# A change to a kernel

A Trainium2 kernel in raw Bass for eight cores. Each change is traced through the code before it is run; then its result is given, and at the end why.

## The inputs

From the reference program:

~~~python
D_MODEL = 1024
BATCH = 1
SEQ = 512
DEPTH = 2
N_EVEN = (DEPTH + 1) // 2
N_ODD = DEPTH // 2
D_FF = 2816
MIX_WIDTH = D_MODEL
ATTN_WIDTH = MIX_WIDTH // 2
DIFF_HEADS = 4
DIFF_HEAD_DIM = ATTN_WIDTH // (2 * DIFF_HEADS)
DIFF_V_DIM = 2 * DIFF_HEAD_DIM
POOL_WIDTH = MIX_WIDTH - ATTN_WIDTH
POOL_GROUPS = 4
POOL_GROUP_DIM = POOL_WIDTH // POOL_GROUPS
POOL_WINDOWS = (2, 4, 8, 16)
EVEN_IN = 3 * ATTN_WIDTH + POOL_WIDTH
CONV_WIDTH = 3
CONV_DIM = D_MODEL
Q_BLOCK = 128
EPS = 1e-6
kernel_name = "hybrid_diffattn_pool_shortconv_macaron"
_drawn_inputs = setup_inputs
def setup_inputs(seed: int = 0) -> dict:
    key = jax.random.key(seed)
    ks = iter(jax.random.split(key, 32))
    f32 = jnp.float32
    def nrm(shape, fan_in):
        return jax.random.normal(next(ks), shape, f32) * (fan_in ** -0.5)
    def gain(shape):
        return jnp.ones(shape, f32) + 0.05 * jax.random.normal(next(ks), shape, f32)
    return {
        "x": jax.random.normal(next(ks), (BATCH, SEQ, D_MODEL), f32),
        "ffn1_norm": gain((DEPTH, D_MODEL)),
        "ffn1_w_gate": nrm((DEPTH, D_MODEL, D_FF), D_MODEL),
        "ffn1_w_up": nrm((DEPTH, D_MODEL, D_FF), D_MODEL),
        "ffn1_w_down": nrm((DEPTH, D_FF, D_MODEL), D_FF),
        "ffn2_norm": gain((DEPTH, D_MODEL)),
        "ffn2_w_gate": nrm((DEPTH, D_MODEL, D_FF), D_MODEL),
        "ffn2_w_up": nrm((DEPTH, D_MODEL, D_FF), D_MODEL),
        "ffn2_w_down": nrm((DEPTH, D_FF, D_MODEL), D_FF),
        "mix_norm": gain((DEPTH, D_MODEL)),
        "even_w_in": nrm((N_EVEN, D_MODEL, EVEN_IN), D_MODEL),
        "even_w_out": nrm((N_EVEN, MIX_WIDTH, D_MODEL), MIX_WIDTH),
        "q_gain": gain((N_EVEN, DIFF_HEAD_DIM)),
        "k_gain": gain((N_EVEN, DIFF_HEAD_DIM)),
        "subln_gain": gain((N_EVEN, DIFF_V_DIM)),
        "lambda_q1": 0.1 * jax.random.normal(next(ks), (N_EVEN, DIFF_HEAD_DIM), f32),
        "lambda_k1": 0.1 * jax.random.normal(next(ks), (N_EVEN, DIFF_HEAD_DIM), f32),
        "lambda_q2": 0.1 * jax.random.normal(next(ks), (N_EVEN, DIFF_HEAD_DIM), f32),
        "lambda_k2": 0.1 * jax.random.normal(next(ks), (N_EVEN, DIFF_HEAD_DIM), f32),
        "w_pool": nrm((N_EVEN, POOL_GROUPS, POOL_GROUP_DIM, POOL_GROUP_DIM), POOL_GROUP_DIM),
        "pool_scale": gain((N_EVEN, POOL_WIDTH)),
        "odd_w_in": nrm((N_ODD, D_MODEL, 3 * CONV_DIM), D_MODEL),
        "conv_w": nrm((N_ODD, CONV_WIDTH, CONV_DIM), CONV_WIDTH),
        "odd_w_out": nrm((N_ODD, CONV_DIM, D_MODEL), CONV_DIM),
    }
def setup_inputs(seed=0):
    import zlib
    import numpy as np
    out = dict(_drawn_inputs(seed))
    spreads = {}
    factors = {'lambda_k2': 3.644}
    for name, (base, spread) in spreads.items():
        noise = np.random.default_rng([zlib.crc32(name.encode()), seed]).standard_normal(out[name].shape)
        drawn = base * np.exp(spread * noise) if base else spread * noise
        out[name] = __import__('jax').numpy.asarray(drawn.astype(out[name].dtype))
    for name, factor in factors.items():
        out[name] = (out[name] * factor).astype(out[name].dtype)
    return out
~~~

## The kernel

This version passes the check below. Parts that the changes do not touch are left out, as marked.

~~~python
from contextlib import ExitStack
import numpy as np
from concourse import mybir
F32 = mybir.dt.float32
F32R = mybir.dt.float32r
ALU = mybir.AluOpType
ACT = mybir.ActivationFunctionType
AX_X = mybir.AxisListType.X
CORES = 8
P = 128
D = 1024
T = 512
FF = 2816
NB = D // P
TB = T // P
FT = FF // P
GROUPS = (4, 3, 3, 3, 3, 3, 3)
HEADS = 4
HD = 64
WINDOWS = (2, 4, 8, 16)
CONV = 3
EPS = 1e-6
X_BLOCKS = (0, 1, 2, 4, 6, 8)
LAM_INIT = 0.8 - 0.6
MASKED = -1e30
OWN = T // CORES
ROWS = OWN + CONV - 1
POOL_ROWS = ROWS + max(WINDOWS) - 1
UNIT = 8 * P
CHUNK = 512
HALVES = D // CHUNK
HALF_NB = NB // 2
CHUNKS = [(c, min(CHUNK, FF - c)) for c in range(0, FF, CHUNK)]
RAW = 20
GX_SLOTS = 8
X_SLOTS = 2
EXTRA = GX_SLOTS + X_SLOTS
SPLIT = 4
MORE_SPLIT = 3
LAG = 2
LEAD = 3
PAIR_LEAD = 5
LAST_LEAD = 7
FFN_UNITS = 3 * D * FF // (P * UNIT)
U_GU = [3 * sum(GROUPS[:q]) for q in range(len(GROUPS))]
U_DOWN = [u + 2 * tiles for u, tiles in zip(U_GU, GROUPS)]
U_K = FFN_UNITS
U_Q = U_K + 4
U_V = U_Q + 4
U_U = U_V + 4
U_EVEN_OUT = U_U + 4
U_FFN = [U_EVEN_OUT + 8, U_EVEN_OUT + 8 + FFN_UNITS]
U_ODD = U_FFN[1] + FFN_UNITS
U_ODD_OUT = U_ODD + 24
U_FFN.append(U_ODD_OUT + 8)
ODD_ORDER = (("c", 0), ("h", 0), ("c", 1), ("h", 1), ("b", 0), ("b", 1))
ODD_END = {which: U_ODD + 4 * (i + 1) for i, which in enumerate(ODD_ORDER)}
ODD_END["c", 0] += 2
UNITS = U_FFN[2] + FFN_UNITS
FFN_GU = 2 * NB * FF // UNIT
FFN_DOWN = FFN_UNITS - FFN_GU
FIRST_EXTRA = U_U + RAW
BEFORE_X = 10
FIRST_MORE = U_EVEN_OUT + 4
MORE_OVER_H = 2
WHOLE = {U_EVEN_OUT, U_EVEN_OUT + 1}
WHOLE |= {U_FFN[2] + u for u in (1, 3, 4, 9, 17, 25, 33)}
N_NORMS = 6
COL_CONV = N_NORMS * NB
COL_PSCALE = COL_CONV + CONV * NB
COL_QGAIN = COL_PSCALE + HEADS
COL_KGAIN, COL_SUB, N_COLS = COL_QGAIN + 1, COL_QGAIN + 2, COL_QGAIN + 3
TURN_NORM = (2, 3, 4, 5)
FIRST_TILES = 2
FIRST_KS = ((0, 1), (2, 3), (4, 5), (6, 7))
WARM = 14
GATE_BANKS = (0, 2)
DOWN_BANKS = (4, 5, 6, 7)
SPREAD_BANK = 7
SUMS_AT, SPREAD_AT = 0, NB - 2
KV_BANK, Q_BANK, STAT_BANK, U_BANK = 0, 4, 5, 7
X_OWN_BANK = 6
KT_BANKS = (6, 7)
QT_BANK = 4
SCORE_BANK = 4
POOL_BANK = 7
WT_BANKS = (6, 6, 3, 3)
O_BANKS, OT_BANKS = (0, 2), (1, 3)
EVEN_OUT = ((0, 4), (0, 6), (1, 4), (0, 0), (1, 0), (0, 2), (1, 6), (1, 2))
PAIR_HEADS = 2
TURN_BANKS = (4, 5)
RES_BANKS = (6, 7)
ODD_BANKS = ((0, 1, 2), (6, 7, 3))
ZT_BANK, BT_BANK = 4, 5
FACTOR_BANK = 3
def tile_bank(t):
    return (*GATE_BANKS, DOWN_BANKS[0])[t] if t <= FIRST_TILES else GATE_BANKS[(t - FIRST_TILES - 1) % 2]
def tile_end(t, u, kinds):
    return u + kinds if t >= FIRST_TILES else len(FIRST_KS)
def down_order(tiles):
    early = range(len(DOWN_BANKS))
    return ([(m, k) for m in early for k in range(tiles - 1)] + [(m, tiles - 1) for m in early]
            + [(m, k) for m in range(len(DOWN_BANKS), NB) for k in range(tiles)])
def stream_plan():
    units = []
    def tile(name, layer, col):
        units.append([(name, layer, k, col, P) for k in range(NB)])
    def rows(name, layer, k, nk, col, width=CHUNK):
        units.append([(name, layer, k + j, col, width) for j in range(nk)])
    def chunk(name, layer, col, width=CHUNK, ks=(0, NB)):
        nk = UNIT // width
        for k in range(ks[0], ks[1], nk):
            rows(name, layer, k, nk, col, width)
    def ffn(which, layer):
        gate, up, down = (f"{which}_w_{kind}" for kind in ("gate", "up", "down"))
        for ks in ((0, HALF_NB), (HALF_NB, NB)):
            chunk(gate, layer, 0, CHUNK, ks)
            chunk(up, layer, 0, CHUNK, ks)
        for col, width in CHUNKS[1:]:
            chunk(gate, layer, col, width)
            chunk(up, layer, col, width)
        for n in range(HALVES):
            chunk(down, layer, n * CHUNK, CHUNK, (0, FT))
    def out_projection(name, order):
        for ks in order:
            for n in range(HALVES):
                chunk(name, 0, n * CHUNK, CHUNK, ks)
    for q, n in enumerate(GROUPS):
        first = sum(GROUPS[:q])
        if q == 0:
            for ks in FIRST_KS:
                units.append([(f"ffn1_w_{kind}", 0, k, t * P, P)
                              for k in ks for t in range(FIRST_TILES) for kind in ("gate", "up")])
        for t in range(max(first, FIRST_TILES), first + n):
            for kind in ("gate", "up"):
                tile(f"ffn1_w_{kind}", 0, t * P)
        tiles = [("ffn1_w_down", 0, first + k, m * P, P) for m, k in down_order(n)]
        for i in range(0, len(tiles), UNIT // P):
            units.append(tiles[i:i + UNIT // P])
    for col in (1, 0, 2, 3):
        chunk("even_w_in", 0, col * CHUNK)
    for n, k in EVEN_OUT:
        rows("even_w_out", 0, k, 2, n * CHUNK)
    ffn("ffn2", 0)
    ffn("ffn1", 1)
    for which, half in ODD_ORDER:
        col = "bch".index(which) * D + half * CHUNK
        if (which, half) == ("c", 0):
            for ks in ((0, HALF_NB), (HALF_NB, NB)):
                chunk("odd_w_in", 0, col, CHUNK, ks)
                chunk("odd_w_in", 0, col + D, CHUNK, ks)
        elif (which, half) != ("h", 0):
            chunk("odd_w_in", 0, col)
    out_projection("odd_w_out", ((0, HALF_NB), (HALF_NB, NB)))
    ffn("ffn2", 1)
    return units
def raw_slots():
    slots, uses, before = [], [], []
    last, count = {}, {}
    oldest = [u % RAW for u in sorted(range(FIRST_EXTRA, FIRST_EXTRA + RAW), key=lambda u: u + 3 * (u - RAW in WHOLE))]
    ring = []
    for i in range(GX_SLOTS // 2):
        ring += [RAW + 2 * i, RAW + 2 * i + 1, oldest[i]]
    ring += oldest[GX_SLOTS // 2:BEFORE_X] + [RAW + GX_SLOTS + i for i in range(X_SLOTS)] + oldest[BEFORE_X:]
    for u in range(UNITS):
        slot = u % RAW if u < FIRST_EXTRA else ring[(u - FIRST_EXTRA) % len(ring)]
        slots.append(slot)
        uses.append(count.get(slot, 0))
        before.append(last.get(slot))
        count[slot] = count.get(slot, 0) + 1
        last[slot] = u
    return slots, uses, before
def split_slots():
    slots, before, counts, last = [], [], [], {}
    count, first = 0, None
    for u in range(UNITS):
        if u in WHOLE:
            slots.append(None)
            before.append(None)
        else:
            if u < FIRST_MORE:
                slot = count % SPLIT
            else:
                first = count if first is None else first
                at = (count - first) % (SPLIT + MORE_SPLIT)
                slot = SPLIT + MORE_SPLIT - 1 - at if at < MORE_SPLIT else (first + at - MORE_SPLIT) % SPLIT
            slots.append(slot)
            before.append(last.get(slot))
            last[slot] = u
            count += 1
        counts.append(count)
    return slots, before, counts
def build(nc, x_in, stream, params, w_pool, lambdas, mask_in, windows_in, ident_in, pairs_in, halo_in, out):
    raw_slot, raw_use, slot_before = raw_slots()
    split_slot, split_before, split_count = split_slots()
    with ExitStack() as ctx:
        def sb(name, shape, dt=F32):
            return ctx.enter_context(nc.sbuf_tensor(name, shape, dt))
        def sem(name):
            return ctx.enter_context(nc.semaphore(name))
        with ExitStack() as later:
            def second_part(name, shape, dt=F32):
                return later.enter_context(nc.sbuf_tensor(name, shape, dt))
            raw_more = second_part("raw_more", [P, EXTRA, UNIT])
            split_more = second_part("split_more", [P, MORE_SPLIT, 2, UNIT], F32R)
        gx = sb("gx", [P, NB, 2, T], F32R)
        with ExitStack() as over_x:
            values = over_x.enter_context(nc.sbuf_tensor("values", [P, TB, T], F32))
            probs = over_x.enter_context(nc.sbuf_tensor("probs", [ROWS, 2, 2, T], F32))
        x = sb("x", [P, NB, T])
        with ExitStack() as over_h:
            def attention(name, shape):
                return over_h.enter_context(nc.sbuf_tensor(name, shape, F32))
            qk_tok = attention("qk_tok", [P, TB + 1, T])
            qk_square = attention("qk_square", [P, 2, T])
            qT = attention("qT", [P, HEADS, ROWS])
        h = sb("h", [P, GROUPS[0], 2, T], F32R)
        raw = sb("raw", [P, RAW, UNIT])
        whi = sb("whi", [P, SPLIT, UNIT], F32R)
        wlo = sb("wlo", [P, SPLIT, UNIT], F32R)
        with nc.sbuf_tensor("hs", [P, FT, 2, ROWS], F32R) as hs:
            pass
        with nc.sbuf_tensor("hs_pairs", [P, FT, 2, OWN], F32R) as hs_pairs:
            pass
        with nc.sbuf_tensor("kT", [P, HEADS, T], F32) as kT:
            pass
        R = sb("R", [P, T])
        acc = sb("acc", [P, T])
        gbuf = sb("gbuf", [P, T])
        ubuf = sb("ubuf", [P, T])
        squares = sb("squares", [P, 2, T])
        with nc.sbuf_tensor("gs_pairs", [P, NB, 2, OWN], F32R) as gs_pairs:
            pass
        with nc.sbuf_tensor("wT", [P, HEADS, TB, ROWS], F32) as wT:
            pass
        gs = sb("gs", [P, NB, 2, ROWS], F32R)
        with nc.sbuf_tensor("pool_w", [P, HEADS, P], F32) as pool_w:
            pass
        ys = sb("ys", [P, NB, 2, ROWS], F32R)
        g32 = sb("g32", [P, NB, ROWS])
        x_tok = sb("x_tok", [ROWS, D])
        with ExitStack() as over_tok:
            over_tok.enter_context(nc.sbuf_tensor("other_tok", [P, 3, CHUNK], F32))
            gx_own = over_tok.enter_context(nc.sbuf_tensor("gx_own", [P, NB, 2, POOL_ROWS], F32R))
        act_tok = sb("act_tok", [P, 2, CHUNK])
        hid_tok = sb("hid_tok", [P, 2, CHUNK])
        square_tok = sb("square_tok", [P, 2, CHUNK])
        u_tok = hid_tok[0:POOL_ROWS, 0, :]
        mask = act_tok[0:ROWS, 0, :]
        windows = act_tok[0:POOL_ROWS, 1, 0:HEADS * ROWS].rearrange("p (a n) -> p a n", n=ROWS)
        pairs = sb("pairs", [P, OWN])
        repeat = sb("repeat", [OWN, P])
        ident = sb("ident", [P, P])
        ones = sb("ones", [P, P])
        halo = sb("halo", [P, 1])
        cols = sb("cols", [P, N_COLS])
        ms4, Rc = (sb(n, [P, TB]) for n in ("ms4", "Rc"))
        qk_ss, qk_ms, qk_rs = (sb(n, [P, TB + 1, 2 * HEADS]) for n in ("qk_ss", "qk_ms", "qk_rs"))
        o_ss, o_ms, o_rs = (sb(n, [ROWS, HEADS]) for n in ("o_ss", "o_ms", "o_rs"))
        ss, ms1, R2 = (sb(n, [ROWS, w]) for n, w in (("ss", 2), ("ms1", 1), ("R2", 1)))
        R2_pairs = sb("R2_pairs", [P, 1])
        warm = sb("warm", [P, 1])
        minus_half = sb("minus_half", [P, 2 * HEADS])
        mx, nbias, sums, rec = (sb(n, [ROWS, 2, 2]) for n in ("mx", "nbias", "sums", "rec"))
        lam_rows = sb("lam_rows", [ROWS, 4, HD])
        lam_prod = sb("lam_prod", [ROWS, 2, HD])
        lam_sum = sb("lam_sum", [ROWS, 2])
        lam_exp = sb("lam_exp", [ROWS, 2])
        lam_pair = sb("lam_pair", [ROWS, 2])
        sub_gain = sb("sub_gain", [P, 1])
        zb = sb("zb", [P, HALVES, HALF_NB, ROWS])
        ps = ctx.enter_context(nc.psum_tensor("ps", [P, 8, T], F32))
        raw_in = [sem(f"raw_in{i}") for i in range(RAW + EXTRA)]
        x_in_done = [sem(f"x_in{i}") for i in range(len(X_BLOCKS) - 1)]
        first_half, hi_first, lo_first = (sem(n) for n in ("first_half", "hi_first", "lo_first"))
        cols_in, consts_in, stored = (sem(n) for n in ("cols_in", "consts_in", "stored"))
        (consts, hi_done, lo_done, w_used, xhi_done, sq_done, acc_zero, sq_added, gx_ready,
         norm_spread, norm_ms, norm_root, norm_diagonal, norm_ps, norm_ready, gate_scaled, up_scaled,
         silu_done, h_new, hhi_done,
         h_ready, down_ps, x_new, gx_own_ready, kv_ps) = (sem(n) for n in (
             "consts hi_done lo_done w_used xhi_done sq_done acc_zero sq_added gx_ready "
             "norm_spread norm_ms norm_root norm_diagonal norm_ps norm_ready gate_scaled up_scaled "
             "silu_done h_new hhi_done "
             "h_ready down_ps x_new gx_own_ready kv_ps").split())
        (lam_sum_ready, lam_exp_ready, norm_stats, rc_ms, rc_ready, qk_squared, qk_summed, qk_factors,
         qk_normed, x_own_ps, x_own_ready, u_taken, kT_ps, kT_ready, qT_ps, qT_ready, v_ready,
         scores_ready, bias_ready, exp_done, probs_ready, wT_ps, wT_ready, o_ps, o_squared, o_summed, o_factors,
         o_normed, oT_ps, y_hi, y_ready, pooled_ps, pooled_ready, pool_ps, pool_scaled, pool_hi,
         pool_ready) = (sem(n) for n in (
             "lam_sum_ready lam_exp_ready norm_stats rc_ms rc_ready qk_squared qk_summed qk_factors "
             "qk_normed x_own_ps x_own_ready u_taken kT_ps kT_ready qT_ps qT_ready v_ready "
             "scores_ready bias_ready exp_done probs_ready wT_ps wT_ready o_ps o_squared o_summed o_factors "
             "o_normed oT_ps y_hi y_ready pooled_ps pooled_ready pool_ps pool_scaled pool_hi "
             "pool_ready").split())
        (tok_new, tok_squared, tok_norm, xT_ps, g32_new, ghi_done, gs_ready, tok_silu,
         hid_new, hidT_ps, hs_hi, hs_ready, c_taken, z_new, b_taken, zT_ps, bT_ps, z_taken, conv_new, conv_hi,
         conv_ready, factor_ps, factor_ready, pair_gate, pair_up, pair_ps, pair_silu, pair_new, pair_hi,
         pair_ready, pair_low, step, pool_step) = (sem(n) for n in (
             "tok_new tok_squared tok_norm xT_ps g32_new ghi_done gs_ready tok_silu "
             "hid_new hidT_ps hs_hi hs_ready c_taken z_new b_taken zT_ps bT_ps z_taken conv_new conv_hi "
             "conv_ready factor_ps factor_ready pair_gate pair_up pair_ps pair_silu pair_new pair_hi "
             "pair_ready pair_low step pool_step").split())
        def raw_unit(u):
            slot = raw_slot[u]
            return raw[:, slot, :] if slot < RAW else raw_more[:, slot - RAW, :]
        def split_unit(u):
            slot = split_slot[u]
            if slot < SPLIT:
                return whi[:, slot, :], wlo[:, slot, :]
            return split_more[:, slot - SPLIT, 0, :], split_more[:, slot - SPLIT, 1, :]
        def splittable(u, used):
            return u < UNITS and (split_before[u] is None or split_before[u] < used)
        def down_last(q, m):
            i = down_order(GROUPS[q]).index((m, GROUPS[q] - 1))
            return U_DOWN[q] + i // (UNIT // P), i % (UNIT // P) == UNIT // P - 1
        def down_count(q, m):
            blocks = [(g, b) for g in range(q + 1) for b in range(NB) if g < q or b <= m]
            return sum(not down_last(g, b)[1] for g, b in blocks)
        def hidden_count(f, c):
            return len(CHUNKS) * f + c + 1
        def up_end(f, c):
            return U_FFN[f] + sum(2 * NB * width // UNIT for _, width in CHUNKS[:c + 1])
        def gate_end(f, c):
            return up_end(f, c) - (NB * CHUNKS[c][1] // UNIT if c else HALF_NB * CHUNK // UNIT)
        def turn_end(s, n):
            if s in (0, 3):
                return (U_EVEN_OUT, U_ODD_OUT)[s // 3] + 6 + 2 * n
            return U_FFN[{1: 0, 2: 1, 4: 2}[s]] + FFN_GU + (n + 1) * FFN_DOWN // HALVES
        def xT(n):
            return ps[:, TURN_BANKS[n], 0:HALF_NB * ROWS].rearrange("p (k n) -> p k n", n=ROWS)
        def spread(columns, width):
            return columns.unsqueeze(2).to_broadcast([P, columns.shape[1], width])
        block = ctx.enter_context(nc.Block())
        @block.sync
        def _(sp):
            def load(u):
                if slot_before[u] in WHOLE:
                    sp.wait_ge(w_used, slot_before[u] + 1)
                elif slot_before[u] is not None:
                    sp.wait_ge(lo_done, split_count[slot_before[u]])
                elif RAW <= raw_slot[u] < RAW + GX_SLOTS:
                    sp.wait_ge(w_used, U_V + (raw_slot[u] - RAW) // 2 + 1)
                elif raw_slot[u] == RAW + GX_SLOTS:
                    sp.wait_ge(o_ps, HEADS)
                sp.dma_start(raw_unit(u), stream[u]).then_inc(raw_in[raw_slot[u]], 16)
            def x_blocks(i):
                own = slice(X_BLOCKS[i], X_BLOCKS[i + 1])
                sp.dma_start(x[:, own, :], x_in[:, own, :]).then_inc(x_in_done[i], 16)
            sp.dma_start(raw_unit(0)[:, 0:CHUNK], stream[0, :, 0:CHUNK]).then_inc(first_half, 16)
            sp.dma_start(raw_unit(0)[:, CHUNK:], stream[0, :, CHUNK:]).then_inc(raw_in[raw_slot[0]], 16)
            x_blocks(1)
            for u in range(1, len(FIRST_KS)):
                load(u)
                x_blocks(u + 1)
            for dst, src in ((lam_rows[:, :, :], lambdas), (ident[:, :], ident_in), (mask, mask_in),
                             (windows, windows_in), (pool_w[:, :, :], w_pool), (halo[:, :], halo_in),
                             (pairs[:, :], pairs_in[:, 0:OWN]), (repeat[:, :], pairs_in[0:OWN, OWN:])):
                sp.dma_start(dst, src).then_inc(consts_in, 16)
            for u in range(4, UNITS):
                load(u)
            for n in range(HALVES):
                sp.wait_ge(tok_new, 2 * 4 + n + 1)
                sp.dma_start(out[:, n * CHUNK:(n + 1) * CHUNK],
                             x_tok[0:OWN, n * CHUNK:(n + 1) * CHUNK]).then_inc(stored, 16)
            sp.wait_ge(stored, 16 * HALVES)
        N_CONSTS = 8 * 16
        @block.gpsimd
        def _(pool):
            pool.memset(ones[:, :], 1.0).then_inc(consts, 1)
            pool.memset(minus_half[:, :], -0.5).then_inc(consts, 1)
            pool.wait_ge(consts, 2)
            for r in range(2):
                if r:
                    pool.wait_ge(norm_ms, 1)
                    pool.tensor_tensor(Rc[:, :], ms4[:, :], minus_half[:, 0:TB], ALU.pow).then_inc(norm_root, 1)
                pool.memset(acc[:, :], 0.0).then_inc(acc_zero, 1)
                pool.wait_ge(acc_zero, r + 1)
                for m in range(NB):
                    pool.wait_ge(sq_done, NB * r + m + 1)
                    pool.tensor_tensor(acc[:, :], acc[:, :], squares[:, m % 2, :],
                                       ALU.add).then_inc(sq_added, 1)
                    pool.wait_ge(sq_added, NB * r + m + 1)
            steps = [0]
            def then(instruction):
                steps[0] += 1
                instruction.then_inc(pool_step, 1)
                pool.wait_ge(pool_step, steps[0])
            def inverse_root(r, mean, total, count, power):
                then(pool.tensor_scalar(mean, total, 1.0 / count, EPS, ALU.mult, ALU.add))
                return pool.tensor_tensor(r, mean, power, ALU.pow)
            pool.wait_ge(rc_ms, 1)
            pool.tensor_tensor(Rc[:, :], ms4[:, :], minus_half[:, 0:TB], ALU.pow).then_inc(rc_ready, 1)
            for i in range(TB + 1):
                rows = P if i < TB else ROWS
                pool.wait_ge(qk_summed, i + 1)
                inverse_root(qk_rs[0:rows, i, :], qk_ms[0:rows, i, :], qk_ss[0:rows, i, :], HD,
                             minus_half[0:rows, :]).then_inc(qk_factors, 1)
            for i in range(HEADS // PAIR_HEADS):
                own = slice(i * PAIR_HEADS, (i + 1) * PAIR_HEADS)
                pool.wait_ge(o_summed, i + 1)
                inverse_root(o_rs[:, own], o_ms[:, own], o_ss[:, own], P,
                             minus_half[0:ROWS, 0:PAIR_HEADS]).then_inc(o_factors, 1)
            for s in range(len(TURN_NORM)):
                pool.wait_ge(tok_squared, 2 * s + 2)
                then(pool.tensor_tensor(ms1[:, :], ss[:, 0:1], ss[:, 1:2], ALU.add))
                inverse_root(R2[:, :], ms1[:, :], ms1[:, :], D, minus_half[0:ROWS, 0:1]).then_inc(tok_norm, 1)
        @block.tensor
        def _(pe):
            def wait_unit(u):
                if u in WHOLE:
                    pe.wait_ge(raw_in[raw_slot[u]], 16 * (raw_use[u] + 1))
                else:
                    pe.wait_ge(lo_done, split_count[u])
            def whole_product(dst, k, rows, u, i, width, begin, end):
                return pe.matmul(dst, g32[:, k, 0:rows], raw_unit(u)[:, i * width:(i + 1) * width], start=begin, stop=end)
            def tile_product(dst, u, i, moving_hi, moving_lo, begin, end):
                hi, lo = (w[:, i * P:(i + 1) * P] for w in split_unit(u))
                pe.matmul(dst, hi, moving_hi, start=begin, stop=False)
                pe.matmul(dst, hi, moving_lo, start=False, stop=False)
                return pe.matmul(dst, lo, moving_hi, start=False, stop=end)
            def row_product(dst, tokens_hi, tokens_lo, u, i, width, begin, end):
                hi, lo = (w[:, i * width:(i + 1) * width] for w in split_unit(u))
                pe.matmul(dst, tokens_hi, hi, start=begin, stop=False)
                pe.matmul(dst, tokens_hi, lo, start=False, stop=False)
                return pe.matmul(dst, tokens_lo, hi, start=False, stop=end)
            def pair_units(bank, tokens, u, ks, n_k, width=CHUNK):
                per_unit = UNIT // width
                dst = ps[:, bank, 0:width]
                for j, k in enumerate(range(*ks)):
                    if j % per_unit == 0:
                        wait_unit(u)
                    if u in WHOLE:
                        done = whole_product(ps[0:OWN, bank, 0:width], k, OWN, u, j % per_unit, width, False, False)
                    else:
                        hi, lo = (w[:, j % per_unit * width:(j % per_unit + 1) * width] for w in split_unit(u))
                        both = tokens[:, k, :, :].rearrange("p a n -> p (a n)")
                        pe.matmul(dst, both, hi, start=k == 0, stop=False)
                        done = pe.matmul(dst, both, lo, start=False, stop=k == n_k - 1)
                    if j % per_unit == per_unit - 1:
                        done.then_inc(w_used, 1)
                        u += 1
                return u
            def row_units(bank, tokens, u, ks, n_k, width=CHUNK, rows=ROWS, first_k=0, last_k=None):
                per_unit = UNIT // width
                last_k = n_k - 1 if last_k is None else last_k
                for j, k in enumerate(range(*ks)):
                    if j % per_unit == 0:
                        wait_unit(u)
                    dst, begin, end = ps[0:rows, bank, 0:width], k == first_k, k == last_k
                    if u in WHOLE:
                        done = whole_product(dst, k, rows, u, j % per_unit, width, begin, end)
                    else:
                        done = row_product(dst, tokens[:, k, 0, 0:rows], tokens[:, k, 1, 0:rows], u, j % per_unit,
                                           width, begin, end)
                    if j % per_unit == per_unit - 1:
                        done.then_inc(w_used, 1)
                        u += 1
                return u
            def square_sums(bank, signal):
                for tb in range(TB):
                    done = pe.matmul(ps[:, bank, tb:tb + 1], acc[:, tb * P:(tb + 1) * P], ones[:, 0:1],
                                     start=True, stop=True)
                done.then_inc(signal, 1)
            def first_tiles():
                banks = [tile_bank(t) + kind for t in range(FIRST_TILES) for kind in range(2)]
                hi, lo = split_unit(0)
                pe.wait_ge(hi_first, 1)
                pe.wait_ge(xhi_done, 1)
                for i, bank in enumerate(banks):
                    pe.matmul(ps[:, bank, :], hi[:, i * P:(i + 1) * P], gx[:, 0, 0, :], start=True, stop=False)
                pe.wait_ge(gx_ready, 1)
                for i, bank in enumerate(banks):
                    pe.matmul(ps[:, bank, :], hi[:, i * P:(i + 1) * P], gx[:, 0, 1, :], start=False, stop=False)
                pe.wait_ge(lo_first, 1)
                for i, bank in enumerate(banks):
                    pe.matmul(ps[:, bank, :], lo[:, i * P:(i + 1) * P], gx[:, 0, 0, :], start=False, stop=False)
                for u, ks in enumerate(FIRST_KS):
                    wait_unit(u)
                    for k in ks[u == 0:]:
                        pe.wait_ge(gx_ready, k + 1)
                        for i, bank in enumerate(banks):
                            done = tile_product(ps[:, bank, :], u, k % 2 * len(banks) + i,
                                                gx[:, k, 0, :], gx[:, k, 1, :], False, k == NB - 1)
                    done.then_inc(w_used, 1)
            def spread_norm(k):
                if k == SUMS_AT:
                    pe.wait_ge(sq_added, NB)
                    square_sums(SPREAD_BANK, norm_spread)
                elif k == SPREAD_AT:
                    pe.wait_ge(norm_diagonal, 1)
                    pe.matmul(ps[:, SPREAD_BANK, :], ones[:, :], gbuf[:, :], start=True, stop=True).then_inc(norm_ps, 1)
            def gate_up(t, u):
                if t > FIRST_TILES:
                    pe.wait_ge(up_scaled, t - 1 if t > FIRST_TILES + 2 else t - FIRST_TILES)
                for kind in range(2):
                    wait_unit(u + kind)
                    for k in range(NB):
                        if t == FIRST_TILES and kind == 0:
                            spread_norm(k)
                        done = tile_product(ps[:, tile_bank(t) + kind, :], u + kind, k,
                                            gx[:, k, 0, :], gx[:, k, 1, :], k == 0, k == NB - 1)
                    done.then_inc(w_used, 1)
            def down(q, u0):
                tiles, per_unit = GROUPS[q], UNIT // P
                if q == 0:
                    pe.wait_ge(up_scaled, FIRST_TILES + 1)
                for i, (m, k) in enumerate(down_order(tiles)):
                    tile = NB * q + m
                    if k == 0 and tile >= len(DOWN_BANKS):
                        pe.wait_ge(x_new, tile - len(DOWN_BANKS) + 1)
                    if i % per_unit == 0:
                        wait_unit(u0 + i // per_unit)
                    if m == 0:
                        pe.wait_ge(h_ready, sum(GROUPS[:q]) + k + 1)
                    done = tile_product(ps[:, DOWN_BANKS[tile % len(DOWN_BANKS)], :], u0 + i // per_unit, i % per_unit,
                                        h[:, k, 0, :], h[:, k, 1, :], k == 0, k == tiles - 1)
                    if i % per_unit == per_unit - 1:
                        done.then_inc(w_used, 1)
                    elif k == tiles - 1:
                        done.then_inc(down_ps, 1)
            pe.wait_ge(consts, 1)
            for _ in range(WARM):
                pe.matmul(ps[:, SPREAD_BANK, 0:P], ones[:, :], ones[:, :], start=True, stop=True)
            first_tiles()
            for q, tiles in enumerate(GROUPS):
                for t in range(tiles):
                    if q or t >= FIRST_TILES:
                        gate_up(sum(GROUPS[:q]) + t, U_GU[q] + 2 * t)
                down(q, U_DOWN[q])
            def all_tokens(u0, j):
                wait_unit(u0 + j)
                ks = (2 * j, 2 * j + 1)
                if j < NB // 2 - 1:
                    order = [(k, tb) for k in ks for tb in range(TB)]
                else:
                    order = [(k, tb) for tb in range(TB) for k in ks]
                pe.wait_ge(gx_ready, NB + ks[1] + 1)
                for k, tb in order:
                    own = slice(tb * P, (tb + 1) * P)
                    done = row_product(ps[:, KV_BANK + tb, :], gx[:, k, 0, own], gx[:, k, 1, own],
                                       u0 + j, k - ks[0], CHUNK, k == 0, k == NB - 1)
                    if k == NB - 1 and tb < TB - 1:
                        done.then_inc(kv_ps, 1)
                done.then_inc(w_used, 1)
            pe.wait_ge(up_scaled, FT)
# ... lines 546 to 560 left out
            def scores(hd):
                if hd:
                    pe.wait_ge(exp_done, hd)
                for c in range(2):
                    part = slice(c * HD, (c + 1) * HD)
                    done = pe.matmul(ps[0:ROWS, SCORE_BANK + c, :], qT[part, hd, :], kT[part, hd, :],
                                     start=True, stop=True)
                done.then_inc(scores_ready, 1)
            def transpose_weights(hd):
                pe.wait_ge(probs_ready, hd + 1)
                if hd:
                    pe.wait_ge(wT_ready, hd)
                for kb in range(TB):
                    done = pe.transpose(ps[:, WT_BANKS[hd], kb * ROWS:(kb + 1) * ROWS],
                                        probs[:, hd % 2, 0, kb * P:(kb + 1) * P], ident[0:ROWS, 0:ROWS])
                done.then_inc(wT_ps, 1)
            def weigh_values(hd):
                pe.wait_ge(wT_ready, hd + 1)
                for kb in range(TB):
                    done = pe.matmul(ps[0:ROWS, O_BANKS[hd // PAIR_HEADS], hd * P:(hd + 1) * P], wT[:, hd, kb, :],
                                     values[:, kb, hd * P:(hd + 1) * P], start=kb == 0, stop=kb == TB - 1)
                done.then_inc(o_ps, 1)
# ... lines 583 to 592 left out
            for hd in range(HEADS):
                done = pe.transpose(ps[:, QT_BANK, hd * ROWS:(hd + 1) * ROWS],
                                    qk_tok[0:ROWS, TB, hd * P:(hd + 1) * P], ident[0:ROWS, 0:ROWS])
            done.then_inc(qT_ps, 1)
            all_tokens(U_V, 1)
            pe.wait_ge(kT_ready, TB)
# ... lines 599 to 624 left out
            def transpose_tokens(s, n):
                pe.wait_ge(tok_new, 2 * s + n + 1)
                for j in range(HALF_NB):
                    at = n * CHUNK + j * P
                    done = pe.transpose(ps[:, TURN_BANKS[n], j * ROWS:(j + 1) * ROWS], x_tok[:, at:at + P],
                                        ident[0:ROWS, 0:ROWS])
                done.then_inc(xT_ps, 1)
# ... lines 632 to 708 left out
            def transpose_heads(i):
                pe.wait_ge(o_normed, i + 1)
                for hd in range(i * PAIR_HEADS, (i + 1) * PAIR_HEADS):
                    done = pe.transpose(ps[:, OT_BANKS[i], hd * ROWS:(hd + 1) * ROWS],
                                        act_tok[0:ROWS, 0, hd * P:(hd + 1) * P], ident[0:ROWS, 0:ROWS])
                done.then_inc(oT_ps, 1)
# ... lines 715 to 733 left out
            def transpose_conv(half, bank, src, ready, done_sem):
                pe.wait_ge(ready, half + 1)
                for j in range(HALF_NB):
                    done = pe.transpose(ps[:, bank, j * ROWS:(j + 1) * ROWS],
                                        src[0:ROWS, half, j * P:(j + 1) * P], ident[0:ROWS, 0:ROWS])
                done.then_inc(done_sem, 1)
# ... lines 740 to 763 left out
        def _(act):
            rounded = [0]
            def ahead(used, before=UNITS):
                while rounded[0] < before and splittable(rounded[0], used):
                    u = rounded[0]
                    rounded[0] += 1
                    if u in WHOLE:
                        continue
                    act.wait_ge(raw_in[raw_slot[u]], 16 * (raw_use[u] + 1))
                    if split_before[u] is not None:
                        act.wait_ge(w_used, split_before[u] + 1)
                    act.activation(split_unit(u)[0], raw_unit(u), ACT.Copy).then_inc(hi_done, 1)
            def gain(norm, m):
                return cols[:, NB * norm + m:NB * norm + m + 1]
            def first_gx(m):
                if m in X_BLOCKS:
                    act.wait_ge(x_in_done[X_BLOCKS.index(m)], 16)
                act.activation(gx[:, m, 0, :], x[:, m, :], ACT.Copy, scale=gain(0, m)).then_inc(xhi_done, 1)
            def first_square(m):
                if m >= 2:
                    act.wait_ge(sq_added, m - 1)
                act.activation(squares[:, m % 2, :], x[:, m, :], ACT.Square).then_inc(sq_done, 1)
# ... lines 786 to 792 left out
            first_gx(0)
            act.wait_ge(raw_in[raw_slot[0]], 16)
            act.activation(split_unit(0)[0][:, CHUNK:], raw_unit(0)[:, CHUNK:], ACT.Copy).then_inc(hi_done, 1)
            rounded[0] = 1
# ... lines 797 to 808 left out
            def hidden(t, slot, u):
                ahead(tile_end(t, u, 1))
                act.wait_ge(gate_scaled, t + 1)
                act.activation(gbuf[:, :], gbuf[:, :], ACT.Silu).then_inc(silu_done, 1)
                ahead(tile_end(t, u, 2))
                act.wait_ge(h_new, t + 1)
                act.activation(h[:, slot, 0, :], ubuf[:, :], ACT.Copy).then_inc(hhi_done, 1)
# ... lines 816 to 831 left out
            def take_qk(i, rows, bank, tb):
                factor = Rc[0:rows, tb:tb + 1]
                act.activation(qk_tok[0:rows, i, :], ps[0:rows, bank, :], ACT.Copy, scale=factor)
                if i >= 2:
                    act.wait_ge(qk_summed, i - 1)
                act.activation(qk_square[0:rows, i % 2, :], ps[0:rows, bank, :], ACT.Square,
                               scale=factor).then_inc(qk_squared, 1)
# ... lines 839 to 854 left out
            for tb in range(TB):
                act.wait_ge(kT_ps, tb + 1)
                act.activation(kT[:, :, tb * P:(tb + 1) * P],
                               ps[:, KT_BANKS[tb % 2], :].rearrange("p (a n) -> p a n", n=P), ACT.Copy,
                               scale=cols[:, COL_KGAIN:COL_KGAIN + 1]).then_inc(kT_ready, 1)
            act.wait_ge(qT_ps, 1)
            act.activation(qT[:, :, :], ps[:, QT_BANK, 0:HEADS * ROWS].rearrange("p (a n) -> p a n", n=ROWS),
                           ACT.Copy, scale=cols[:, COL_QGAIN:COL_QGAIN + 1]).then_inc(qT_ready, 1)
# ... lines 863 to 872 left out
            def take_weights(hd):
                act.wait_ge(wT_ps, hd + 1)
                act.activation(wT[:, hd, :, :],
                               ps[:, WT_BANKS[hd], 0:TB * ROWS].rearrange("p (a n) -> p a n", n=ROWS),
                               ACT.Copy).then_inc(wT_ready, 1)
            def take_heads(i):
                part = slice(i * PAIR_HEADS * P, (i + 1) * PAIR_HEADS * P)
                act.wait_ge(o_ps, (i + 1) * PAIR_HEADS)
                act.activation(act_tok[0:ROWS, 0, part], ps[0:ROWS, O_BANKS[i], part], ACT.Copy)
                act.activation(square_tok[0:ROWS, 0, part], ps[0:ROWS, O_BANKS[i], part],
                               ACT.Square).then_inc(o_squared, 1)
            def round_heads(i):
                act.wait_ge(oT_ps, i + 1)
                act.activation(ys[:, i * PAIR_HEADS:(i + 1) * PAIR_HEADS, 0, :],
                               ps[:, OT_BANKS[i], i * PAIR_HEADS * ROWS:(i + 1) * PAIR_HEADS * ROWS]
                               .rearrange("p (a n) -> p a n", n=ROWS), ACT.Copy, scale=sub_gain[:, 0:1]).then_inc(y_hi, 1)
# ... lines 889 to 925 left out
            def square_half(s, n):
                act.wait_ge(tok_new, 2 * s + n + 1)
                act.activation(square_tok[0:ROWS, n, :], x_tok[:, n * CHUNK:(n + 1) * CHUNK], ACT.Square,
                               accum_out=ss[:, n:n + 1]).then_inc(tok_squared, 1)
            def round_half(s, n):
                act.wait_ge(g32_new, 2 * s + n + 1)
                blocks = slice(n * HALF_NB, (n + 1) * HALF_NB)
                dst, rows = (gs_pairs, OWN) if s == 3 else (gs, ROWS)
                act.activation(dst[:, blocks, 0, :], g32[:, blocks, 0:rows], ACT.Copy).then_inc(ghi_done, 1)
# ... lines 935 to 944 left out
            def take_hidden(f, c):
                act.wait_ge(hidT_ps, hidden_count(f, c))
                tiles = CHUNKS[c][1] // P
                act.activation(hs[:, 4 * c:4 * c + tiles, 0, :],
                               ps[:, TURN_BANKS[c % 2], 0:tiles * ROWS].rearrange("p (a n) -> p a n", n=ROWS),
                               ACT.Copy).then_inc(hs_hi, 1)
# ... lines 951 to 964 left out
            def by_channel(kind, c):
                return ps[:, TURN_BANKS[c % 2], kind * CHUNK // 2:kind * CHUNK // 2 + CHUNKS[c][1] // 2]
            def last_ffn():
                def silu(c):
                    act.wait_ge(pair_ps, c + 1)
                    if c >= 2:
                        act.wait_ge(pair_new, c - 1)
                    act.activation(square_tok[:, 0, c % 2 * CHUNK // 2:c % 2 * CHUNK // 2 + CHUNKS[c][1] // 2],
                                   by_channel(0, c), ACT.Silu).then_inc(pair_silu, 1)
                def round_pairs(c):
                    tiles = CHUNKS[c][1] // P
                    act.wait_ge(pair_new, c + 1)
                    act.activation(hs_pairs[:, 4 * c:4 * c + tiles, 0, :],
                                   square_tok[:, 1, c % 2 * CHUNK // 2:c % 2 * CHUNK // 2 + CHUNKS[c][1] // 2]
                                   .rearrange("p (a n) -> p a n", n=OWN), ACT.Copy).then_inc(pair_hi, 1)
# ... lines 980 to 1012 left out
            def round_conv(half):
                act.wait_ge(conv_new, half + 1)
                act.activation(ys[:, half * HALF_NB:(half + 1) * HALF_NB, 0, 0:OWN],
                               g32[:, half * HALF_NB:(half + 1) * HALF_NB, 0:OWN], ACT.Copy).then_inc(conv_hi, 1)
            def take_c(half, end):
                ahead(end - LAG)
                act.wait_ge(w_used, end)
                act.wait_ge(tok_norm, 3)
                act.activation(act_tok[0:ROWS, half, :], ps[0:ROWS, ODD_BANKS[half][0], :], ACT.Copy,
                               scale=R2[:, 0:1]).then_inc(c_taken, 1)
            def take_b(half, end):
                ahead(end - LAG)
                act.wait_ge(w_used, end)
                act.activation(square_tok[0:ROWS, half, :], ps[0:ROWS, ODD_BANKS[half][2], :], ACT.Copy,
                               scale=R2[:, 0:1]).then_inc(b_taken, 1)
            def take_z(half):
                zT = ps[:, ZT_BANK, 0:HALF_NB * ROWS].rearrange("p (k n) -> p k n", n=ROWS)
                act.wait_ge(zT_ps, half + 1)
                act.activation(zb[:, half, :, CONV - 1:], zT[:, :, 0:OWN], ACT.Copy)
                act.activation(zb[:, half, :, 0:CONV - 1], zT[:, :, OWN:ROWS], ACT.Copy,
                               scale=halo[:, 0:1]).then_inc(z_taken, 1)
# ... lines 1034 to 1048 left out
        def _(dve):
            steps = [0]
            def then(instruction):
                steps[0] += 1
                instruction.then_inc(step, 1)
                dve.wait_ge(step, steps[0])
            rest = [0]
            def ahead(used, before=UNITS):
                while rest[0] < before and splittable(rest[0], used):
                    rest_of_unit()
            def rest_of_unit():
                u = rest[0]
                rest[0] += 1
                if u not in WHOLE:
                    hi, lo = split_unit(u)
                    dve.wait_ge(hi_done, split_count[u])
                    dve.tensor_tensor(lo, raw_unit(u), hi, ALU.subtract).then_inc(lo_done, 1)
            def lead(end):
                ahead(end - LAG, end + LEAD)
            def rest_of_gx(r, m):
                dve.wait_ge(xhi_done, NB * r + m + 1)
                dve.scalar_tensor_tensor(gx[:, m, 1, :], x[:, m, :], cols[:, NB * r + m:NB * r + m + 1],
                                         gx[:, m, 0, :], ALU.mult, ALU.subtract).then_inc(gx_ready, 1)
            def rest_of_first(part, rounded, split):
                dve.wait_ge(rounded, 1)
                dve.tensor_tensor(split_unit(0)[1][:, part], raw_unit(0)[:, part], split_unit(0)[0][:, part],
                                  ALU.subtract).then_inc(split, 1)
            rest_of_gx(0, 0)
            rest_of_first(slice(0, CHUNK), hi_first, lo_first)
            rest_of_first(slice(CHUNK, UNIT), hi_done, lo_done)
            rest[0] = 1
            rest_of_gx(0, 1)
# ... lines 1081 to 1139 left out
            def sum_qk(i, rows):
                dve.wait_ge(qk_squared, i + 1)
                dve.reduce_sum(qk_ss[0:rows, i, :],
                               qk_square[0:rows, i % 2, :].rearrange("p (a n) -> p a n", n=HD),
                               AX_X).then_inc(qk_summed, 1)
            def norm_qk(i, rows):
                by_head = qk_tok[0:rows, i, :].rearrange("p (a n) -> p a n", n=HD)
                dve.wait_ge(qk_factors, i + 1)
                dve.tensor_tensor(by_head, by_head,
                                  qk_rs[0:rows, i, :].unsqueeze(2).to_broadcast([rows, 2 * HEADS, HD]),
                                  ALU.mult).then_inc(qk_normed, 1)
# ... lines 1151 to 1164 left out
            def row_maxima(hd):
                pair = ps[0:ROWS, SCORE_BANK:SCORE_BANK + 2, :]
                dve.wait_ge(scores_ready, hd + 1)
                then(dve.tensor_tensor(pair, pair, mask.unsqueeze(1).to_broadcast([ROWS, 2, T]), ALU.add))
                then(dve.reduce_max(mx[:, hd % 2, :], pair, AX_X))
                dve.tensor_scalar(nbias[:, hd % 2, :], mx[:, hd % 2, :], -HD ** -0.5, None,
                                  ALU.mult).then_inc(bias_ready, 1)
            def combine(hd):
                dve.wait_ge(exp_done, hd + 1)
                then(dve.reciprocal(rec[:, hd % 2, :], sums[:, hd % 2, :]))
                then(dve.tensor_tensor(rec[:, hd % 2, :], rec[:, hd % 2, :], lam_pair[:, :], ALU.mult))
                then(dve.tensor_scalar(probs[:, hd % 2, 1, :], probs[:, hd % 2, 1, :], rec[:, hd % 2, 1:2], None,
                                       ALU.mult))
                dve.scalar_tensor_tensor(probs[:, hd % 2, 0, :], probs[:, hd % 2, 0, :], rec[:, hd % 2, 0:1],
                                         probs[:, hd % 2, 1, :], ALU.mult, ALU.add).then_inc(probs_ready, 1)
            def sum_heads(i):
                part = slice(i * PAIR_HEADS * P, (i + 1) * PAIR_HEADS * P)
                dve.wait_ge(o_squared, i + 1)
                dve.reduce_sum(o_ss[:, i * PAIR_HEADS:(i + 1) * PAIR_HEADS],
                               square_tok[0:ROWS, 0, part].rearrange("p (a n) -> p a n", n=P),
                               AX_X).then_inc(o_summed, 1)
            def norm_heads(i):
                part = slice(i * PAIR_HEADS * P, (i + 1) * PAIR_HEADS * P)
                by_head = act_tok[0:ROWS, 0, part].rearrange("p (a n) -> p a n", n=P)
                dve.wait_ge(o_factors, i + 1)
                dve.tensor_tensor(by_head, by_head, o_rs[:, i * PAIR_HEADS:(i + 1) * PAIR_HEADS].unsqueeze(2)
                                  .to_broadcast([ROWS, PAIR_HEADS, P]), ALU.mult).then_inc(o_normed, 1)
            def rest_of_heads(i):
                own = slice(i * PAIR_HEADS, (i + 1) * PAIR_HEADS)
                dve.wait_ge(y_hi, i + 1)
                dve.scalar_tensor_tensor(ys[:, own, 1, :],
                                         ps[:, OT_BANKS[i], i * PAIR_HEADS * ROWS:(i + 1) * PAIR_HEADS * ROWS]
                                         .rearrange("p (a n) -> p a n", n=ROWS), sub_gain[:, 0:1],
                                         ys[:, own, 0, :], ALU.mult, ALU.subtract).then_inc(y_ready, 1)
# ... lines 1199 to 1232 left out
            def residual(s, n, coefficient):
                lead(turn_end(s, n))
                dve.wait_ge(w_used, turn_end(s, n))
                if s == 0:
                    dve.wait_ge(x_own_ready, 2)
                half = slice(n * CHUNK, (n + 1) * CHUNK)
                dve.scalar_tensor_tensor(x_tok[:, half], ps[0:ROWS, RES_BANKS[n], :], coefficient, x_tok[:, half],
                                         ALU.mult, ALU.add).then_inc(tok_new, 1)
# ... lines 1241 to 1251 left out
            def turn(s, transposed, next_u, coefficient):
                residual(s, 0, coefficient)
                lead(transposed)
                split_half(s, 0)
                residual(s, 1, coefficient)
                ahead(next_u, next_u + 6)
                split_half(s, 1)
                ahead(next_u + 1)
            def split_hidden(f, c):
                tiles = CHUNKS[c][1] // P
                dve.wait_ge(hs_hi, hidden_count(f, c))
                dve.tensor_tensor(hs[:, 4 * c:4 * c + tiles, 1, :],
                                  ps[:, TURN_BANKS[c % 2], 0:tiles * ROWS].rearrange("p (a n) -> p a n", n=ROWS),
                                  hs[:, 4 * c:4 * c + tiles, 0, :], ALU.subtract).then_inc(hs_ready, 1)
# ... lines 1266 to 1284 left out
                def multiply(c):
                    part = slice(c % 2 * CHUNK // 2, c % 2 * CHUNK // 2 + CHUNKS[c][1] // 2)
                    dve.wait_ge(pair_silu, c + 1)
                    dve.tensor_tensor(square_tok[:, 1, part],
                                      ps[:, TURN_BANKS[c % 2], CHUNK // 2:CHUNK // 2 + CHUNKS[c][1] // 2],
                                      square_tok[:, 0, part], ALU.mult).then_inc(pair_new, 1)
                def rest_of_pairs(c):
                    part = slice(c % 2 * CHUNK // 2, c % 2 * CHUNK // 2 + CHUNKS[c][1] // 2)
                    tiles = CHUNKS[c][1] // P
                    dve.wait_ge(pair_new, c + 1)
                    dve.wait_ge(pair_hi, c + 1)
                    dve.tensor_tensor(hs_pairs[:, 4 * c:4 * c + tiles, 1, :],
                                      square_tok[:, 1, part].rearrange("p (a n) -> p a n", n=OWN),
                                      hs_pairs[:, 4 * c:4 * c + tiles, 0, :], ALU.subtract).then_inc(pair_ready, 1)
# ... lines 1299 to 1319 left out
            def gate_h(half, end):
                lead(end)
                dve.wait_ge(w_used, end)
                dve.wait_ge(tok_norm, 3)
                dve.wait_ge(c_taken, half + 1)
                dve.scalar_tensor_tensor(hid_tok[0:ROWS, half, :], ps[0:ROWS, ODD_BANKS[half][1], :], R2[:, 0:1],
                                         act_tok[0:ROWS, half, :], ALU.mult, ALU.mult).then_inc(z_new, 1)
            def convolve(half):
                total = g32[:, half * HALF_NB:(half + 1) * HALF_NB, 0:OWN]
                def tap(j):
                    at = COL_CONV + NB * j + half * HALF_NB
                    return spread(cols[:, at:at + HALF_NB], OWN)
                def conv_term(j):
                    return squares[:, j - 1, 0:HALF_NB * OWN].rearrange("p (k n) -> p k n", n=OWN)
# ... lines 1334 to 1362 left out
def token_order(core):
    start = core * OWN
    near = list(range(OWN)) + list(range(OWN - ROWS, 0)) + list(range(OWN - POOL_ROWS, OWN - ROWS))
    near = [(start + t) % T for t in near]
    return near + [t for t in range(T) if t not in near]
def lay_out(w):
    w = {name: np.asarray(a) for name, a in w.items()}
    stream = np.empty((UNITS, P, UNIT), np.float32)
    for u, blocks in enumerate(stream_plan()):
        at = 0
# ... lines 1373 to 1379 left out
    rows += [np.tile(w[name][0], 2)[None] for name in ("q_gain", "k_gain")] + [w["subln_gain"]]
    lambdas = np.stack([w[name][0] for name in ("lambda_q1", "lambda_q2", "lambda_k1", "lambda_k2")])
    shared = {
# ... lines 1383 to 1385 left out
        "lambdas": np.ascontiguousarray(np.tile(lambdas[None], (ROWS, 1, 1))),
        "ident_in": np.eye(P, dtype=np.float32),
        "pairs_in": np.ascontiguousarray(np.concatenate(
            [np.tile(np.eye(OWN, dtype=np.float32), (2, 1)), np.tile(np.eye(OWN, dtype=np.float32), (2, 2))], 1)),
    }
    by_core = []
    for core in range(CORES):
# ... lines 1393 to 1408 left out
_INS = ["x_in", "stream", "params", "w_pool", "lambdas", "mask_in", "windows_in", "ident_in", "pairs_in",
        "halo_in"]
def kernel(**inputs):
# ... lines 1412 to 1415 left out
    args = [nc.dram_tensor(name, by_core[0][name].shape, F32, kind="ExternalInput").ap() for name in _INS]
    out = nc.dram_tensor("out", (OWN, D), F32, kind="ExternalOutput").ap()
# ... lines 1418 to 1421 left out
~~~

## The check

Each version is built for the chip and then run in the instruction-level simulator with its race detector on. The run must end, and the outputs must be finite and agree with the reference within bounds. A version can fail by a data race, a semaphore race, a deadlock, NaN or inf, wrong values, a read of memory that it has not written, or a refusal by the build. The simulator fills memory that was never written with NaN and refuses most reads of bytes that still belong to an earlier tile.

## Change 1, to the kernel above

~~~diff
--- before.py
+++ after.py
@@ -33,10 +33,11 @@
 CHUNKS = [(c, min(CHUNK, FF - c)) for c in range(0, FF, CHUNK)]
 RAW = 20
 GX_SLOTS = 8
-X_SLOTS = 2
-EXTRA = GX_SLOTS + X_SLOTS
+X_SLOTS = 4
+QK_SLOTS = 2
+EXTRA = GX_SLOTS + X_SLOTS + QK_SLOTS
 SPLIT = 4
-MORE_SPLIT = 3
+MORE_SPLIT = 1
 LAG = 2
 LEAD = 3
 PAIR_LEAD = 5
@@ -158,7 +159,7 @@
     slots, uses, before = [], [], []
     last, count = {}, {}
     oldest = [u % RAW for u in sorted(range(FIRST_EXTRA, FIRST_EXTRA + RAW), key=lambda u: u + 3 * (u - RAW in WHOLE))]
-    ring = []
+    ring = [RAW + GX_SLOTS + X_SLOTS + i for i in range(QK_SLOTS)]
     for i in range(GX_SLOTS // 2):
         ring += [RAW + 2 * i, RAW + 2 * i + 1, oldest[i]]
     ring += oldest[GX_SLOTS // 2:BEFORE_X] + [RAW + GX_SLOTS + i for i in range(X_SLOTS)] + oldest[BEFORE_X:]
@@ -340,8 +341,10 @@
                     sp.wait_ge(lo_done, split_count[slot_before[u]])
                 elif RAW <= raw_slot[u] < RAW + GX_SLOTS:
                     sp.wait_ge(w_used, U_V + (raw_slot[u] - RAW) // 2 + 1)
-                elif raw_slot[u] == RAW + GX_SLOTS:
+                elif RAW + GX_SLOTS <= raw_slot[u] < RAW + GX_SLOTS + X_SLOTS:
                     sp.wait_ge(o_ps, HEADS)
+                elif raw_slot[u] >= RAW + GX_SLOTS + X_SLOTS:
+                    sp.wait_ge(qT_ps, 1)
                 sp.dma_start(raw_unit(u), stream[u]).then_inc(raw_in[raw_slot[u]], 16)
             def x_blocks(i):
                 own = slice(X_BLOCKS[i], X_BLOCKS[i + 1])
~~~

### Trace

1. The diff, hunk by hunk.
 - Constants: `X_SLOTS` 2 to 4, a new `QK_SLOTS = 2`, `EXTRA` 10 to 14, `MORE_SPLIT` 3 to 1. These size `raw_more`, `split_more` and `raw_in`, and steer `split_slots()`.
 - `raw_slots()`: the ring begins with slots 32 and 33.
 - `load(u)`: slots 28 to 31 wait `o_ps >= HEADS`; slots 32 and 33 wait `qT_ps >= 1`.

2. Space and addresses, counted from the base of this stack. `UNIT` is 1024 fp32, 4 KiB per partition.
 - Before: `raw_more` 10 x 4 = 40 KiB, `split_more` 3 x 8 = 24 KiB. After: 56 + 8. Both total 64 KiB, so there is no growth.
 - What lies beneath: `gx` 0-32K. `x` 32-48K, shared with `values` 32-40K and `probs` 40-48K. `h` 48-64K, shared with `qk_tok` 48-58K (2 KiB per index), `qk_square` 58-62K and `qT` from 62K, 1056 bytes. `raw` starts at 64K.
 - New places: slots 20-27 on `gx`, 28-29 on `values`, 30-31 on `probs`, 32-33 on `qk_tok[:, 0..3]`. The one extra split slot is 56-64K, over `qk_tok[:, 4]`, `qk_square` and `qT`. Nothing reaches `raw`.

3. Semaphore count. `raw_in` grows from 30 to 34; with the named lists of 25, 37 and 33, plus 5, 3 and 3, the sum is 140. The Trainium skill's overview gives the 256 on the core, of which some are reserved; four more likely fit.

4. The ring by hand. `U_K` = 66, `U_Q` = 70, `U_V` = 74, `U_U` = 78, `U_EVEN_OUT` = 82, `FIRST_EXTRA` = 98, `UNITS` = 320.
 - Sorted with the WHOLE shift, `oldest` starts 18, 19, 0, 1, 4, 2, 5, 3, 6, 7.
 - Ring: 32, 33, 20, 21, 18, 22, 23, 19, 24, 25, 0, 26, 27, 1, then 4, 2, 5, 3, 6, 7, then 28-31, then 8-17. The length is 2 + 12 + 6 + 4 + 10 = 34, each slot once.
 - First trips: u=98 in slot 32, 99 in 33, 100 in 20. Middle: 118-121 in 28-31. From u=132 on, `slot_before` is u-34; the last, 319, follows 285.

5. Does the DMA for u=98 overwrite `qk_tok` before its readers finish? Its wait is `sp.wait_ge(qT_ps, 1)`, and `qT_ps` is raised by the transposes of `qk_tok[0:ROWS, TB, ...]`, not of blocks 0-3. The key transposes are in left-out lines. Their place is still bounded: PE later executes `pe.wait_ge(kT_ready, TB)`, ACT raises `kT_ready` only after `act.wait_ge(kT_ps, tb + 1)`, and between the query transposes and that wait stands only `all_tokens(U_V, 1)`, which transposes nothing. Had a key transpose come later, the passing code would hang at that wait. So all four precede the query transposes in PE order. The TensorE page of the Trainium skill says matmuls complete in program order, so `qT_ps` = 1 covers those reads.

6. Other accessors of 48-56K. `take_qk` writes and `norm_qk` rewrites `qk_tok` in place; both feed the transposes. `h` is read by `down`, earlier on PE. The former split slot over 48-56K no longer exists. Printed lines show no later use of `qk_tok`.

7. Are slots 30 and 31 safe over `probs`? `weigh_values(3)` waits `wT_ready >= 4`, which needs `wT_ps` = 4 from `transpose_weights(3)`, the last read of `probs`. That same function then raises `o_ps` to 4 after its reads of `values`. `probs` fills only 66 partitions, whereas the DMA writes 128; the rest held `x[:, 4..7]`. The readers of `x` use full partitions and so finished before `probs` could be written over them, which precedes `o_ps` = 4. Each of the four slots has its own wait, so the order does not lean on the queue.

8. Can the sync queue block in a cycle? u=98 waits `qT_ps`, which needs units through 77 at most, all issued. u=100 waits `w_used >= 75`, u=113 (slot 2 after WHOLE unit 82) `w_used >= 83`, u=116 (slot 6 after unit 86) the `lo_done` of 86, u=118 `o_ps` 4. Attention and the even output projection use only units below 90. No wait looks forward. `raw_in` of a slot is raised again only after the earlier unit's `lo_done` or `w_used`, so each threshold has one producer.

9. Split slots with `MORE_SPLIT = 1`. At u=86 the count is 84 (82 and 83 are WHOLE), so `first` = 84.
 - u=86: at=0, slot 4, no predecessor. u=87: slot 0 after unit 80. 88: slot 1 after 81. 89: slot 2 after 84. 90: slot 3 after 85. 91: slot 4 after 86.
 - Every slot recurs at distance five in the count, including the last units.
 - Is slot 4's first write gated? Previously unit 86 had slot 6, at 40 + 16 = 56K: the same hi bytes 56-60K and lo bytes 60-64K. The calls around it (`FIRST_MORE`, `MORE_OVER_H`) are left out, but they limit by unit number and unit 86 keeps its address.
 - 87 and 88 now take old slots under `act.wait_ge(w_used, split_before[u] + 1)`, which is stricter.

10. Does the shallower depth deadlock? `splittable` requires `split_before[u] < used`, so `ahead(used)` never waits for `w_used` above `used`, whatever the depth. `lead(end)` admits u-5 < end-2, through end+2, exactly its cap `end + LEAD`; every unit below `end` is still split before `wait_ge(w_used, end)`.
 - Turn 0: `lead(88)` admits 90 after unit 85, needing `w_used` 86. Unit 85 is `(0, 0)`, the first two heads, whose `ys` come before the residual.
 - In turns 0 to 2 `ahead(next_u, next_u + 6)` now reaches `next_u + 4`, requiring `w_used` = `next_u`. `residual(s, 1)` already waited for `turn_end(s, 1)`, 90 for s=0, equal to `U_FFN[0]`.

11. Does DVE wait on a hi half that ACT holds back? In the odd layer, `lead(230)` for `gate_h(0)` wants units through 232. ACT's `take_c(0, 228)` admits 230; `take_c(1, 234)` calls `ahead(232)` before its own wait and supplies the rest up to 236. Banks (0,1,2) and (6,7,3) are distinct, so PE needs no DVE answer there. The calls in `last_ffn` with `PAIR_LEAD` and `LAST_LEAD` are left out.

12. Weighing. The riskiest new access is the early DMA of units 98 and 99 over `qk_tok[:, 0..3]`; `sp.wait_ge(qT_ps, 1)`, with `pe.wait_ge(kT_ready, TB)` bounding the key transposes, closes it. A remaining possibility is a left-out `ahead` call tuned to the deeper split ring, which would show as a hang. The forecast is that the version passes.

Verdict before the run: it passes the check (chance of passing: 83 in 100).

### Result

The version passed the check. It also gave the right result on a Trainium2 chip.

## Why change 1 passed

A near version failed with a data race:

~~~text
RaceCondition: Single-core race (core 0)
WRITE(split_more) without proper synchronization with prior op WRITE(raw) that updates raw_in0 to 96, but this WRITE only waited on raw_in0 >= 80. The prior op is SDMA packets on HWDGE queue of SP (qSPDynamicHW) engines 0,1,2,3,4,5,6,7,8,9,10,11,12,13,14,15 (#121 on engine 0).
Prior Instruction I-262 :  SP DMACopy wait:S[lo_done]>=81 out=[dt.float32@raw_set:[[20480, 128], [1, 1024]]] in=[dt.float32@stream_set+14155776:[[1024, 128], [1, 1024]]] queue=qSPDynamicHW mode=Copy oob_is_err=True cce_op=AluOpType.bypass single_packet=False ant_dge_precooked=True  update:S[raw_in0]+=16
[cut]
~~~

From that version to this one:

~~~diff
--- before.py
+++ after.py
@@ -204,5 +204,4 @@
                 return later.enter_context(nc.sbuf_tensor(name, shape, dt))
             raw_more = second_part("raw_more", [P, EXTRA, UNIT])
-            second_part("qk_gap", [P, UNIT])
             split_more = second_part("split_more", [P, MORE_SPLIT, 2, UNIT], F32R)
         gx = sb("gx", [P, NB, 2, T], F32R)
~~~

It could most easily have broken where `split_more` ends. Recounted from the declarations, the allocations from `gx` through `h` fill 32 + 16 + 16 = 64 KiB, and `raw` starts there. `raw_more` is 14 slots of 4 KiB and, with `MORE_SPLIT = 1`, `split_more` is 8 KiB, so `split_more` covers 56 to 64 KiB and stops where `raw` begins.

The near version's `second_part("qk_gap", [P, UNIT])` pushed it 4 KiB up, to 60 to 68 KiB. Its lo half then lay on raw slot 0. The message fits. I-262 reads the stream at 14155776 / 131072 = unit 108, which the ring puts in slot 0, and it waits `lo_done>=81`, the count of unit 80. That is slot 0's previous raw unit and says nothing about the extra split slot. The other write is likely DVE's lo write for a slot-4 unit before 108; the message does not name it.

`slot_before` orders raw loads only within a raw slot, and no wait covers an overlap between `raw` and `split_more`. That rule comes from the code, and the message confirms its effect.

The new raw slots over `qk_tok` are held by `sp.wait_ge(qT_ps, 1)`. The new ones over `probs`, and slots 28 and 29, which already lay over `values`, are held by `sp.wait_ge(o_ps, HEADS)`.

The trace in hindsight. The forecast was right. Step 2 decided the layout: "Nothing reaches `raw`" is exactly what the near version lost. Steps 5 and 7 closed the early DMA loads over attention's buffers. 

Step 5 bounded the key transposes, which stand in left-out lines, by the printed `pe.wait_ge(kT_ready, TB)`. Step 6 spoke only for printed uses of `qk_tok`. Steps 9 to 11 leaned in part on left-out callers of `ahead`. The pass settles step 12's doubt about a hang in one of those calls for the simulator, and the separate right result on a Trainium2 chip speaks for the run made there.

To carry over. When slots in overlaid buffers are traded between pools by hand, add up in bytes where the last overlay ends against the start of the next live buffer, and check that each slot's first-use wait covers the last readers of the bytes it lands on.
